# A change to a kernel

A Trainium2 kernel in Tile. Each change is traced through the code before it is run; then its result is given, and at the end why.

## The inputs

From the reference program:

~~~python
D_MODEL = 2048
BATCH = 1
SEQ = 512
DEPTH = 1
PLE_DIM = 256
A_HEADS = 16
A_KV_GROUPS = 4
A_REP = A_HEADS // A_KV_GROUPS
HEAD_DIM = 64
A_WIDTH = A_HEADS * HEAD_DIM
A_KV_WIDTH = A_KV_GROUPS * HEAD_DIM
CMP_LEN = 32
CMP_STRIDE = 16
CMP_RATIO = CMP_LEN // CMP_STRIDE
SEL_BLOCK = 64
SEL_TOP_N = 16
WINDOW = 512
Q_BLOCK = 128
FORCE_BONUS = 1000.0
B_WIDTH = D_MODEL // 2
B_GROUPS = 8
B_GROUP_DIM = B_WIDTH // B_GROUPS
B_CHUNK = 128
N_BRANCHES = 2
NEG = -1e30
EPS = 1e-6
IN_SPLITS = [A_WIDTH,
             6 * A_KV_WIDTH,
             3 * A_HEADS,
             A_WIDTH,
             2 * B_WIDTH,
             B_WIDTH,
             N_BRANCHES * D_MODEL]
IN_WIDTH = int(sum(IN_SPLITS))
SPLIT_IDX = [int(c) for c in np.cumsum(IN_SPLITS)[:-1]]
kernel_name = "hybrid_nsa_gmlp_gated_block"
_drawn_inputs = setup_inputs
def setup_inputs(seed: int = 0) -> dict:
    key = jax.random.key(seed)
    ks = jax.random.split(key, 24)
    f32 = jnp.float32
    nrm = lambda k, shape, sc: jax.random.normal(k, shape, f32) * sc
    L = DEPTH
    return {
        "x": nrm(ks[0], (BATCH, SEQ, D_MODEL), 1.0),
        "p": nrm(ks[1], (DEPTH, BATCH, SEQ, PLE_DIM), 1.0),
        "norm_g": 1.0 + nrm(ks[2], (L, D_MODEL), 0.05),
        "w_in": nrm(ks[3], (L, D_MODEL, IN_WIDTH), D_MODEL ** -0.5),
        "cmp_pe_k": nrm(ks[4], (L, CMP_LEN, HEAD_DIM), 0.1),
        "cmp_w1_k": nrm(ks[5], (L, CMP_LEN, HEAD_DIM, HEAD_DIM), (CMP_LEN * HEAD_DIM) ** -0.5),
        "cmp_w2_k": nrm(ks[6], (L, HEAD_DIM, HEAD_DIM), HEAD_DIM ** -0.5),
        "cmp_pe_v": nrm(ks[7], (L, CMP_LEN, HEAD_DIM), 0.1),
        "cmp_w1_v": nrm(ks[8], (L, CMP_LEN, HEAD_DIM, HEAD_DIM), (CMP_LEN * HEAD_DIM) ** -0.5),
        "cmp_w2_v": nrm(ks[9], (L, HEAD_DIM, HEAD_DIM), HEAD_DIM ** -0.5),
        "ln_v_g": 1.0 + nrm(ks[10], (L, B_WIDTH), 0.05),
        "ln_v_b": nrm(ks[11], (L, B_WIDTH), 0.02),
        "sgu_w": nrm(ks[12], (L, B_GROUPS, B_CHUNK, B_CHUNK), B_CHUNK ** -0.5),
        "sgu_b": 1.0 + nrm(ks[13], (L, B_GROUPS, B_CHUNK), 0.05),
        "w_up_a": nrm(ks[14], (L, A_WIDTH, D_MODEL), A_WIDTH ** -0.5),
        "w_up_b": nrm(ks[15], (L, B_WIDTH, D_MODEL), B_WIDTH ** -0.5),
        "w_out": nrm(ks[16], (L, D_MODEL, D_MODEL), D_MODEL ** -0.5),
        "w_ple": nrm(ks[17], (L, PLE_DIM, D_MODEL), PLE_DIM ** -0.5),
        "w_ple_gate": nrm(ks[18], (L, D_MODEL, D_MODEL), D_MODEL ** -0.5),
        "final_g": 1.0 + nrm(ks[19], (D_MODEL,), 0.05),
    }
def setup_inputs(seed=0):
    import zlib
    import numpy as np
    out = dict(_drawn_inputs(seed))
    spreads = {}
    factors = {'norm_g': 2.693,
     'cmp_pe_k': 8.0,
     'cmp_w1_k': 4.451,
     'cmp_w2_k': 4.421,
     'cmp_pe_v': 21.044,
     'ln_v_g': 8.0,
     'ln_v_b': 33.621,
     'sgu_b': 6.026}
    for name, (base, spread) in spreads.items():
        noise = np.random.default_rng([zlib.crc32(name.encode()), seed]).standard_normal(out[name].shape)
        drawn = base * np.exp(spread * noise) if base else spread * noise
        out[name] = __import__('jax').numpy.asarray(drawn.astype(out[name].dtype))
    for name, factor in factors.items():
        out[name] = (out[name] * factor).astype(out[name].dtype)
    return out
~~~

## The kernel

This version passes the check below. Parts that the changes do not touch are left out, as marked.

~~~python
import math
from collections import deque
from contextlib import ExitStack
from functools import partial
import numpy as np
import concourse.bass as bass
import concourse.tile as tile
from concourse import mybir
from concourse._compat import with_exitstack
from concourse.masks import make_identity
F32 = mybir.dt.float32
F32R = mybir.dt.float32r
# ... lines 13 to 15 left out
AX = mybir.AxisListType
PSUM = bass.MemoryType.PSUM
P = 128
S = 512
D = 2048
TT = S // P
KT = D // P
# ... lines 23 to 26 left out
EPS = 1e-6
# ... lines 28 to 42 left out
def kernel_body(ctx: ExitStack, tc: tile.TileContext, x, p, norm_g, w_in,
# ... lines 44 to 61 left out
    nc.gpsimd.memset(eps_t, EPS)
# ... lines 63 to 67 left out
    nc.scalar.activation(warm, eps_t, AF.Sqrt)
# ... lines 69 to 86 left out
    def act_h(k, sl=slice(None)):
        return act_part("h", k, sl)
    def act_l(k, sl=slice(None)):
# ... lines 90 to 100 left out
    def high(hi, src, scale=None):
        if scale is None:
            nc.scalar.copy(hi, src)
        else:
            nc.scalar.mul(hi, src, scale)
    def low(hi, lo, src, scale=None):
        if scale is None:
            nc.vector.tensor_tensor(out=lo, in0=src, in1=hi.bitcast(F32), op=ALU.subtract)
        else:
            nc.vector.scalar_tensor_tensor(out=lo, in0=src, scalar=scale, in1=hi.bitcast(F32),
                                           op0=ALU.mult, op1=ALU.subtract)
    def split(hi, lo, src, scale=None, later=False):
        high(hi, src, scale)
        if later:
            deferred.append(lambda: low(hi, lo, src, scale))
        else:
            low(hi, lo, src, scale)
    jobs, subs, loads = [], [], []
    background = deque()
    rings = {"raw": 3, "b11": 4, "b12": 4}
    ring_loads = {tag: [] for tag in rings}
    last_sub, before = [], []
# ... lines 123 to 131 left out
    def add_job(job):
        jobs.append(job)
        if job.kind == "S":
# ... lines 135 to 142 left out
            for p, j in products(job.kt):
                last = {"7": ("b11",), "4": ("b12", "b21"), "3": ("b22",)}.get(p, ())
                for tag in last:
# ... lines 146 to 192 left out
    def split_to(i, more=1):
        while state["high"] < len(subs):
# ... lines 195 to 201 left out
            elif k >= job.kt - job.tail:
                hi = f_tiles["tail"]("h", k - job.kt + job.tail)
# ... lines 204 to 210 left out
        while state["low"] <= min(i, len(subs) - 1):
# ... lines 212 to 215 left out
            elif k >= job.kt - job.tail:
                pt[1] = f_tiles["tail"]("l", k - job.kt + job.tail)
# ... lines 218 to 223 left out
    def pop():
        state["due"] += state["pops"]
        while state["due"] >= 1:
            state["due"] -= 1
            if background:
                background.popleft()()
# ... lines 230 to 344 left out
    def evac_v(b):
        def f(ps):
            for t in range(TT):
                src = ps[t][:, :256].rearrange("p (g d) -> p g d", g=GROUPS)
                split(vt[:, b, t, :, 0:HD], vt[:, b, t, :, HD:], src)
                if b == 1:
                    nc.scalar.activation(gates[:, t], ps[t][:, 256:304], AF.Tanh, scale=0.5)
                    nc.vector.tensor_scalar(out=gates[:, t], in0=gates[:, t], scalar1=1.0, scalar2=0.5,
                                            op0=ALU.add, op1=ALU.mult)
# ... lines 354 to 368 left out
    def evac_za(ft):
        def f(ps):
# ... lines 371 to 376 left out
            nc.scalar.activation(t, ps, AF.Tanh, scale=0.5)
            def gate():
                nc.vector.scalar_tensor_tensor(out=t, in0=t, scalar=1.0, in1=ps, op0=ALU.add, op1=ALU.mult)
                for sl in halves:
                    nc.gpsimd.tensor_tensor(out=o32[:, ft, sl], in0=o32[:, ft, sl], in1=t[:, sl], op=ALU.mult)
# ... lines 382 to 406 left out
    dram = ctx.enter_context(tc.tile_pool(name="dram", bufs=1, space=bass.MemoryType.DRAM))
    spill = dram.tile([S, D], F32, name="spill")
# ... lines 409 to 423 left out
    for cg in range(4):
# ... lines 425 to 447 left out
    def block(t, c):
        return slice(t * P, t * P + P), slice(c, c + 512)
    def later(f):
        deferred.append(lambda: deferred.append(f))
    def evac_u(c):
        def f(ps):
            for t in range(TT):
# ... lines 455 to 457 left out
                nc.gpsimd.dma_start(u_dram[block(t, 512 * c)], o)
        return f
    def part_act(p, k, t):
        sl = slice(t * P, t * P + P)
# ... lines 462 to 468 left out
    def evac_quad(final, place=None, tiles=True):
        keep = {}
        def e(p, ps):
# ... lines 472 to 476 left out
            elif p in "372":
                other, row, c = {"3": ("6", 0, 512), "7": ("5", 2, 512), "2": ("1", 0, 0)}[p]
                for t in range(2):
                    o = keep[other][t]
                    if place:
                        o = place(row + t, c)
# ... lines 483 to 488 left out
            else:
                for t in range(2):
                    if place:
                        (final or nc.scalar.copy)(place(2 + t, 0), ps[t])
# ... lines 493 to 495 left out
    def final_vn(t, c, o, src):
        nc.scalar.activation(o, src, AF.Gelu_apprx_tanh)
        def rest():
            nc.vector.bn_stats(bst[:, t, c // 512], o)
            nc.gpsimd.dma_start(vn_dram[block(t, c)], o)
        later(rest)
    def final_zb(t, c, o, src):
        g = mix["pool"].tile([P, 512], F32, tag="v", name="g", bufs=2)
        nc.scalar.activation(g, src, AF.Tanh, scale=0.5)
        def rest():
            nc.vector.scalar_tensor_tensor(out=o, in0=g, scalar=1.0, in1=src, op0=ALU.add, op1=ALU.mult)
            nc.gpsimd.dma_start(zb_dram[block(t, c)], o)
# ... lines 508 to 516 left out
        return (oa_slot[p][:, i, k, t * P:t * P + P] for i in range(2))
    gate_dram = [dram.tile([S, D], F32, name=f"gate{n}") for n in range(2)]
    def final_gate(n, c0):
        def f(t, c, o, src):
            nc.scalar.activation(o, src, AF.Tanh, scale=0.5)
            nc.gpsimd.dma_start(gate_dram[n][block(t, c0 + c)], o)
        return f
    for q, (c, n) in enumerate(((0, 0), (0, 1), (1024, 0), (1024, 1))):
        add_job(Job(f"m{q}", "S", w_in, C_M + D * n + c, 512, KT, part_act, evac_quad(final_gate(n, c)),
                    (("o", "t", "s"), ("g", "t", "s"))[q % 2]))
    up_tiles = {}
    def gate_columns(n, cg):
        return gate_dram[n][:, 512 * cg:512 * cg + 512].rearrange("(t p) c -> p t c", p=P)
    def load_gate_a(cg):
        nc.gpsimd.dma_start(new_part("l", cg, F32), gate_columns(0, cg))
    def load_gate_b(cg):
        up_tiles[cg] = new_s4(cg - 1, F32) if cg in (1, 2) else new_x()
        nc.gpsimd.dma_start(up_tiles[cg], gate_columns(1, cg))
    kept = set()
    def place_up_a(t, c):
        cg = c // 512
        if cg not in kept:
            kept.add(cg)
            new_part("h", cg, F32)
        return parts_of["h"][cg][:, t]
    def gate_a(cg, t):
        o = parts_of["h"][cg][:, t]
        nc.vector.scalar_tensor_tensor(out=o, in0=parts_of["l"][cg][:, t], scalar=1.0, in1=o,
                                       op0=ALU.add, op1=ALU.mult)
    def evac_up(cg):
        def e(ps):
            g = up_tiles[cg]
            for t in range(TT):
                nc.vector.scalar_tensor_tensor(out=g[:, t], in0=g[:, t], scalar=1.0, in1=ps[t],
                                               op0=ALU.add, op1=ALU.mult)
                nc.gpsimd.tensor_tensor(out=g[:, t], in0=g[:, t], in1=parts_of["h"][cg][:, t], op=ALU.add)
        return e
    for i in range(2):
        add_job(Job(f"ua{i}", "S", w_up_a, 1024 * i, 512, 8, oa_act, evac_quad(None, lambda t, c, i=i: place_up_a(t, 1024 * i + c)),
                    (("o", "t", "s"), ("g", "t", "s"))[i]))
    for cg in range(4):
        add_job(Job(f"ub{cg}", "N", w_up_b, 512 * cg, 512, 8, ob_act, evac_up(cg), (ys, xs)[cg % 2]))
    x_tiles = {}
    x2_dram = dram.tile([S, D], F32, name="x2_d")
    x2t_dram = dram.tile([P, 2, 4, S], F32R, name="x2t_d")
    s3x_dram = dram.tile([P, 2, 8, 256], F32R, name="s3x_d")
    def add_x(cg, t, src):
        nc.vector.tensor_tensor(out=x_tiles[cg][:, t], in0=x_tiles[cg][:, t], in1=src, op=ALU.add)
    def evac_out(cg):
        def e(ps):
            for t in range(TT):
                add_x(cg, t, ps[t])
        return e
    for cg in range(2):
        add_job(Job(f"wo{cg}", "N", w_out, 512 * cg, 512, KT, h_act, evac_out(cg), (ys, xs)[cg]))
    add_job(Job("wo2", "S", w_out, 1536, 512, KT, part_act,
                evac_quad(lambda t, c, o, src: add_x(2 if c else 3, t, src), tiles=False), ("o", "t", "s"), c2=1024))
    f_tiles, x2_tiles, sg_tiles = {}, {}, {}
    ss = small[:, 48:64].rearrange("p (t c) -> p t c", t=TT)
    def place(tag, dtype):
        return actp.tile([P, 4, S], dtype, tag=tag, name="p_" + tag)
    def ple_add(cg, t, sg):
        nc.vector.scalar_tensor_tensor(out=sg, in0=sg, scalar=1.0, in1=ple_t[cg][:, t],
                                       op0=ALU.add, op1=ALU.mult)
        sl = x2_tiles[cg][:, t]
        nc.vector.scalar_tensor_tensor(out=sl, in0=sg, scalar=0.5, in1=sl, op0=ALU.mult, op1=ALU.add)
        return sl
    def evac_first(ps):
        sg_tiles[0] = new_x()
        for t in range(TT):
            nc.scalar.activation(sg_tiles[0][:, t], ps[t], AF.Tanh, scale=0.5)
    def final_sg(o, src):
        nc.scalar.activation(o, src, AF.Tanh, scale=0.5)
    def place_sg(t, c):
        cg = 2 if c else 1
        if cg not in sg_tiles:
            sg_tiles[cg] = place("h3" if c else "h2", F32)
        return sg_tiles[cg][:, t]
    def final_add(cg, t):
        sl = ple_add(cg, t, sg_tiles[cg][:, t])
        deferred.append(lambda: nc.scalar.activation(sg_tiles[cg][:, t], sl, AF.Square, accum_out=ss[:, t, cg:cg + 1]))
    def final_weigh(cg, t):
        sl = x2_tiles[cg][:, t]
        nc.gpsimd.tensor_tensor(out=sl, in0=sl, in1=f_tiles["fg"][:, 512 * cg:512 * cg + 512], op=ALU.mult)
    waiting = []
    def evac_last(ps, t):
        fg = f_tiles["fg"]
        if t == 0:
            f_tiles["rs"] = f_tiles["pool"].tile([P, TT, 2], F32, name="rs")
        r = f_tiles["rs"]
        sg = stream.tile([P, 512], F32, tag="hi", name="sg", bufs=4)
        nc.scalar.activation(sg, ps[t], AF.Tanh, scale=0.5)
        nc.scalar.activation(warm, eps_t, AF.Sqrt)
        nc.vector.tensor_reduce(out=r[:, t, 0:1], in_=ss[:, t, 0:3], axis=AX.X, op=ALU.add)
        nc.vector.tensor_scalar(out=r[:, t, 0:1], in0=r[:, t, 0:1], scalar1=1.0 / D, scalar2=EPS,
                                op0=ALU.mult, op1=ALU.add)
        sl = ple_add(3, t, sg)
        for f in waiting:
            f()
        waiting.clear()
        nc.scalar.activation(sg, sl, AF.Square, accum_out=ss[:, t, 3:4])
        last = t == TT - 1
        if last:
            nc.vector.tensor_tensor(out=sl, in0=sl, in1=fg[:, 1536:], op=ALU.mult)
        nc.scalar.activation(r[:, t, 1:2], ss[:, t, 3:4], AF.Sqrt, bias=r[:, t, 0:1], scale=1.0 / D)
        rs = r[:, t, 0:1]
        nc.vector.reciprocal(rs, r[:, t, 1:2])
        def put(cg):
            c = slice(512 * cg, 512 * cg + 512)
            rows, o = out[t * P:t * P + P, c], x2_tiles[cg][:, t]
            if not last:
                nc.vector.scalar_tensor_tensor(out=o, in0=o, scalar=rs, in1=fg[:, c], op0=ALU.mult, op1=ALU.mult)
                nc.sync.dma_start(rows, o)
            elif cg == 0:
                nc.scalar.mul(o, o, rs)
                nc.scalar.dma_start(rows, o)
            else:
                nc.vector.tensor_scalar(out=o, in0=o, scalar1=rs, scalar2=None, op0=ALU.mult)
                nc.sync.dma_start(rows, o)
        for cg in (0, 1, 2):
            put(cg)
        if t > 1:
            put(3)
        else:
            waiting.append(lambda: put(3))
        if not last:
            nc.scalar.activation(warm, eps_t, AF.Tanh)
    def gate_act(p, k, t):
        if p != "7":
            return part_act(p, k, t)
        sl = slice(t * P, t * P + P)
        return tuple(s3x[k // 4][:, k % 4, slice(sl.start + o, sl.stop + o)] for o in (0, 256))
    s3x = []
    add_job(Job("pg0", "N", w_ple_gate, 0, 512, KT, h_act, evac_first, zs))
    add_job(Job("pg1", "S", w_ple_gate, 512, 512, KT, gate_act, evac_quad(final_sg, place_sg), ("o", "s", "t")))
    add_job(Job("pg3", "N", w_ple_gate, 1536, 512, KT, h_act, evac_last, ("s", "s", "g", "g"), tail=8))
    run = gemm()
    with tc.tile_pool(name="xin", bufs=4, side="right") as xin:
        xt = [xin.tile([P, D], F32, tag="xt", name=f"xt{t}") for t in range(TT)]
        pl_in["out"] = xin.tile([P, 4, TT, 512], F32, name="ple", bufs=1)
        p_nat = xin.tile([P, TT, 256], F32, name="p_nat", bufs=1)
        pl_in["h"], pl_in["l"] = ob_h[:, 0:2], ob_l[:, 0:2]
        sq = ob_h[:, 4:8].rearrange("p f t -> p (f t)")
        g_row = xin.tile([KT, P], F32, name="g_row", bufs=1)
        g_col = xin.tile([P, KT], F32, name="g_col", bufs=1)
        st = xin.tile([P, TT, 2], F32, name="st", bufs=1)
        order = xin.tile([P, 1], F32, name="order", bufs=1)
        nc.sync.dma_start(p_nat, p.rearrange("(t p) c -> p t c", p=P))
        nc.gpsimd.dma_start(g_row, norm_g.rearrange("(k p) -> k p", p=P))
        load_to(2)
        for t in range(TT):
            nc.sync.dma_start(xt[t], x[t * P:t * P + P])
            if t == 1:
                load_to(3)
        spin = bank("o", "ps_spin")
        def keep_busy(n):
            for _ in range(n):
                nc.tensor.matmul(spin[:, :P], ident, ident, start=True, stop=True)
        def stats(t):
            nc.scalar.activation(sq, xt[t], AF.Square, accum_out=st[:, t, 0:1])
            nc.scalar.activation(st[:, t, 1:2], st[:, t, 0:1], AF.Sqrt, bias=eps_t, scale=1.0 / D)
        def scale(t):
            nc.vector.reciprocal(st[:, t, 0:1], st[:, t, 1:2])
            nc.vector.tensor_scalar(out=xt[t], in0=xt[t], scalar1=st[:, t, 0:1], scalar2=None, op0=ALU.mult)
        banks = {}
        def turn(k):
            b = banks[k] = bank("ssggssttoossttoo"[k], "ps_x")
            for t in range(TT):
                nc.tensor.transpose(b[:, t * P:t * P + P], xt[t][:, k * P:k * P + P], ident)
        def turned(k):
            split(act_h(k), act_l(k), banks[k], g_col[:, k:k + 1])
        keep_busy(8)
        state["more"] = 0
        for j in range(2):
            b = bank("t", "ps_p")
            for t in range(TT):
                nc.tensor.transpose(b[:, t * P:t * P + P], p_nat[:, t, j * P:j * P + P], ident)
            split(pl_in["h"][:, j], pl_in["l"][:, j], b)
            split_to(j, 0)
        split_to(3, 0)
        fill(8)
        b = bank("o", "ps_g")
        nc.tensor.transpose(b[:, :KT], g_row, ident[:KT, :KT])
        nc.vector.tensor_copy(g_col, b[:, :KT])
        for t in range(2):
            stats(t)
            scale(t)
        split_to(5, 0)
        stats(2)
        fill(8)
        scale(2)
        stats(3)
        split_to(7, 0)
        scale(3)
        nc.gpsimd.tensor_copy(order, st[:, 3, 0:1])
        fill(8)
        split_to(8, 0)
        for k in (0, 2):
            fill(2)
            turn(k)
            turn(k + 1)
            turned(k)
            turned(k + 1)
        fill(4)
        for cg in range(4):
# ... lines 722 to 755 left out
    with tc.tile_pool(name="cmp", bufs=1) as cmp:
# ... lines 757 to 773 left out
        for n in range(2):
# ... lines 775 to 781 left out
            for c in (slice(0, 8), slice(8, 16)):
                background.append(lambda n=n, c=c: split(w1t["h"][:, c, n], w1t["l"][:, c, n], w1r[n][:, c]))
        finish("vc1")
        while background:
# ... lines 786 to 810 left out
        nc.scalar.activation(t, y, AF.Tanh, scale=0.5)
        nc.vector.scalar_tensor_tensor(out=y, in0=t, scalar=1.0, in1=y, op0=ALU.add, op1=ALU.mult)
        for r in range(4):
            nc.vector.tensor_scalar(out=h[:, :, r], in0=y, scalar1=0.5, scalar2=None, op0=ALU.mult)
# ... lines 815 to 835 left out
    def scores(s):
# ... lines 837 to 841 left out
        for hh in range(2):
# ... lines 843 to 850 left out
            for j in range(len(br)):
                nc.vector.tensor_tensor_reduce(
                    out=pt[:, j * n:j * n + n], in0=o[:, j], in1=b0[:, 512 - n:], scale=-SLOPE[h], scalar=3.0e38,
                    op0=ALU.add, op1=ALU.min, accum_out=st[:, 0, j, hh:hh + 1])
            pts.append(pt)
        def exps():
            for hh in range(2):
                for j in range(len(br)):
                    sl = pts[hh][:, j * n:j * n + n]
                    nc.scalar.activation(sl, sl, AF.Exp, bias=st[:, 0, j, hh:hh + 1], scale=-1.0,
                                         accum_out=st[:, 1, j, hh:hh + 1])
        deferred.append(lambda: deferred.append(exps))
        prob[s] = (pts, st)
    def weigh(s):
# ... lines 865 to 867 left out
        nc.vector.reciprocal(st[:, 1, :nb], st[:, 1, :nb])
        gv = gates[:, i].rearrange("p (b h) -> p b h", b=3)[:, 1 + br[0]:1 + br[0] + nb, 2 * ft:2 * ft + 2]
        nc.vector.tensor_tensor(out=st[:, 0, :nb], in0=st[:, 1, :nb], in1=gv, op=ALU.mult)
        for hh in range(2):
            for j in range(nb):
                sl = pts[hh][:, j * n:j * n + n]
                nc.vector.tensor_scalar(out=sl, in0=sl, scalar1=st[:, 0, j, hh:hh + 1], scalar2=None, op0=ALU.mult)
# ... lines 875 to 900 left out
    def values(s, bi):
# ... lines 902 to 908 left out
        for e, (j, k) in enumerate(bl[bi]):
            w = vt[:, br[j], k, g]
            first = br[j] == 0 and bi == 0 and e == 0
            last = br[j] == 1 and bi == len(bl) - 1 and e == len(bl[bi]) - 1
            nc.tensor.matmul(o, w, hi[:, e * 256:e * 256 + 256], start=first, stop=False)
            nc.tensor.matmul(o, w, lo[:, e * 256:e * 256 + 256], start=False, stop=last)
        if i % 2 == 0 and br[-1] == 1 and bi == len(bl) - 1:
            fold(ft, i // 2)
    def fold(ft, hf):
# ... lines 918 to 925 left out
        def add():
# ... lines 927 to 929 left out
            if gated:
                nc.gpsimd.tensor_tensor(out=dst, in0=dst, in1=tf, op=ALU.mult)
# ... lines 932 to 946 left out
    def cmp_softmax(g):
# ... lines 948 to 953 left out
        def exps():
            for r in range(4):
                nc.scalar.activation(c[:, :, r], c[:, :, r], AF.Exp, scale=SLOPE[4 * g + r])
        def shift():
            nc.vector.tensor_tensor(out=c, in0=c, in1=c0.unsqueeze(2).to_broadcast([P, TT, 4, NCMP]), op=ALU.add)
            nc.vector.tensor_reduce(out=st[:, 0], in_=c, axis=AX.X, op=ALU.max)
# ... lines 960 to 964 left out
    def cmp_weigh(g):
        c, st = pct_t["c"]
        nc.vector.tensor_reduce(out=st[:, 0], in_=c, axis=AX.X, op=ALU.add)
        nc.vector.reciprocal(st[:, 0], st[:, 0])
        nc.vector.tensor_tensor(out=st[:, 1], in0=st[:, 0], in1=gates[:, :, 4 * g:4 * g + 4], op=ALU.mult)
        nc.gpsimd.tensor_tensor(out=c, in0=c, in1=st[:, 1].unsqueeze(3).to_broadcast([P, TT, 4, NCMP]), op=ALU.mult)
        nc.gpsimd.tensor_tensor(out=c[:, 0], in0=c[:, 0], in1=cm.unsqueeze(1).to_broadcast([P, 4, NCMP]), op=ALU.mult)
# ... lines 972 to 1117 left out
    for i in range(12):
        background.extend(oa_items[2 * i:2 * i + 2] + sum_items[i:i + 1])
# ... lines 1120 to 1135 left out
    for hf in range(2):
# ... lines 1137 to 1139 left out
        nc.vector.tensor_tensor(out=ws[hf], in0=b.rearrange("p (g t) -> p g t", g=4),
                                in1=tri.unsqueeze(1).to_broadcast([P, 4, P]), op=ALU.mult)
        nc.gpsimd.dma_start(ws_dram[:, 4 * hf:4 * hf + 4], ws[hf])
        fill(4)
    while background:
# ... lines 1145 to 1153 left out
    for c in range(4):
        background.extend(s4_chunk(c))
# ... lines 1156 to 1163 left out
    assert not background
    ln = {}
    def aggregate():
        for t in range(TT):
            nc.vector.bn_aggr(mv[:, t], bst[:, t])
        nc.scalar.activation(sd, mv[:, :, 1], AF.Sqrt, bias=eps_t)
        nc.vector.reciprocal(sd, sd)
# ... lines 1171 to 1174 left out
    def ln_load(t, c):
        ln[t, c] = mix["pool"].tile([P, 512], F32, tag="v", name="v", bufs=2)
        nc.gpsimd.dma_start(ln[t, c], vn_dram[block(t, c * 512)])
    def ln_affine(t, c):
        v = ln.pop((t, c))
        nc.vector.scalar_tensor_tensor(out=v, in0=v, scalar=mv[:, t, 0:1], in1=ln["g0"], op0=ALU.subtract, op1=ALU.mult)
        nc.vector.scalar_tensor_tensor(out=v, in0=v, scalar=sd[:, t:t + 1], in1=ln["g1"], op0=ALU.mult, op1=ALU.add)
        nc.gpsimd.dma_start(vl_dram[block(t, c * 512)], v)
    def nothing():
        pass
    def group(g):
# ... lines 1186 to 1197 left out
        def spatial():
# ... lines 1199 to 1201 left out
            def gate():
                u, z = (w[n].rearrange("p t c -> p (t c)") for n in "uz")
                nc.vector.scalar_tensor_tensor(out=u, in0=b, scalar=sgu_bt[:, g:g + 1], in1=u, op0=ALU.add, op1=ALU.mult)
                nc.vector.tensor_tensor(out=u, in0=u, in1=z, op=ALU.mult)
# ... lines 1206 to 1216 left out
        return [first, second] + 4 * [nothing] + [spatial, nothing, nothing, turn]
    background.append(aggregate)
    for c in range(2):
        background.append(lambda c=c: ln_rows(c))
        todo = [lambda t=t, c=c: ln_load(t, c) for t in range(2)]
        for t in range(TT):
            todo += [lambda t=t, c=c: ln_affine(t, c), nothing]
            if t < 2:
                todo.append(lambda t=t, c=c: ln_load(t + 2, c))
        background.extend(todo)
    for g in range(8):
        background.extend(group(g))
# ... lines 1229 to 1244 left out
    assert not background
# ... lines 1246 to 1263 left out
    for cg in range(3):
        load_gate_b(cg)
    def gate_up_a(cg):
        background.extend(lambda t=t: gate_a(cg, t) for t in range(TT))
# ... lines 1268 to 1279 left out
    for cg in range(4):
        finish(f"ub{cg}")
        assert not background
# ... lines 1283 to 1291 left out
    for c in range(4):
        background.extend(sum_chunk(c))
    state["pops"] = 0.7
    def columns(src, cg):
        return src[:, 512 * cg:512 * cg + 512].rearrange("(t p) c -> p t c", p=P)
    def load_x(cg, t):
        x_tiles[cg] = t
        nc.gpsimd.dma_start(t, columns(x, cg))
    def store_x2(cg):
        nc.gpsimd.dma_start(columns(x2_dram, cg), x_tiles[cg])
    def turn_x2(cg, banks, dest, n, third=None):
# ... lines 1303 to 1319 left out
                for i, t in enumerate((hi, lo)):
                    nc.gpsimd.dma_start(s3x_dram[:, i, k], t)
            def subtract():
                for i, b in enumerate(pair):
                    sub(o[:, i], b[:, lo_t], o[:, i])
                parts_later(hi, lo, o, store)
            deferred.append(subtract)
        return f
    def quad_places():
        o = quad["pool"].tile([P, 2, 256], F32, tag="hs", name="third", bufs=3)
        st = quad["pool"].tile([P, 2, S], F32R, tag="ls", name="stage", bufs=3)
        return o, st[:, :, lo_t], st[:, :, hi_t]
    def stream_places():
        return [stream.tile([P, 2, 256], dt, tag=tag, name="third", bufs=n)
                for dt, tag, n in ((F32, "lo", 3), (F32R, "hi", 4), (F32R, "lo", 3))]
    def stage(k, b):
        o = quad["pool"].tile([P, 2, S], F32R, tag="hs", name="x2t", bufs=3)
        split(o[:, 0], o[:, 1], b, later=True)
        deferred.append(lambda: nc.gpsimd.dma_start(x2t_dram[:, :, k], o))
    load_x(0, new_x())
    finish("wo0")
    store_x2(0)
    fill(6)
    turn_x2(0, "to", stage, 8, third_sum(quad_places))
    load_x(1, new_x())
    finish("wo1")
    assert not background
    store_x2(1)
    load_s3()
    fill(4 * 8)
    turn_x2(1, "gg", lambda k, b: split(ob_h[:, k], ob_h[:, 4 + k], b, later=True), 4,
            third_sum(stream_places))
    load_x(2, new_x())
    fill(4 * 6)
    load_x(3, new_s4(1, F32))
    fill(4 * 6)
    store_x2(2)
    x2_parts = {i: {0: new_part(i, 0)} for i in "hl"}
    for n, i in enumerate("hl"):
        nc.gpsimd.dma_start(x2_parts[i][0], x2t_dram[:, n])
    turn_x2(2, "gg", lambda k, b: split(ob_l[:, k], ob_l[:, 4 + k], b, later=True), 4)
    finish("wo2")
    for n, i in enumerate("hl"):
        x2_parts[i].update({1: ob_h[:, 4 * n:4 * n + 4], 2: ob_l[:, 4 * n:4 * n + 4], 3: new_part(i, 1)})
        parts_of[i].update(x2_parts[i])
    def x2_chunk(c, fourth):
        k1, k2 = slice(2 * c, 2 * c + 2), slice(2 * c + 8, 2 * c + 10)
        w = {}
        def s1():
            o = w["1"] = new_sum()
            add(o, act_h(k1, hi_t), act_h(k2, hi_t))
            add(o, o, act_l(k1, hi_t))
            add(o, o, act_l(k2, hi_t))
            parts_later(sum_part("5", k1, lo_t), sum_part("5", k1, hi_t), o, lambda: w.update(ready=True))
        def s2():
            o = w["2"] = new_sum()
            sub(o, w["1"], act_h(k1, lo_t))
            sub(o, o, act_l(k1, lo_t))
            parts_later(sum_part("6", k1, lo_t), sum_part("6", k1, hi_t), o)
        def s4():
            assert w["ready"]
            o = w["1"]
            sub(o, act_h(k2, lo_t), w["2"])
            add(o, o, act_l(k2, lo_t))
            parts_later(sum_part("3", k1, lo_t), sum_part("3", k1, hi_t), o)
        return [s1, s2] + fourth * [s4, nothing]
    sums_of["5"] = [place("h2", F32R), place("l2", F32R)]
    sums_of["6"] = [place("h3", F32R), place("l3", F32R)]
    sums_of["3"][0] = new_s4(0)
    background.extend(x2_chunk(0, True) + x2_chunk(1, True))
    state["pops"] = 0.8
    fill(10)
    store_x2(3)
    turn_x2(3, "os", lambda k, b: split(act_h(12 + k), act_l(12 + k), b, later=True), 8)
    sums_of["3"][1] = new_s4(1)
    background.extend(x2_chunk(2, False) + x2_chunk(3, False))
    finish("pg0")
    assert not background
    new_sum = partial(stream.tile, [P, 2, 256], F32, tag="lo", name="sum", bufs=3)
    background.extend(s4_chunk(2, new_sum) + s4_chunk(3, new_sum))
    state["pops"] = 0.5
    def load_x2(cg, t):
        x2_tiles[cg] = t
        nc.gpsimd.dma_start(t, columns(x2_dram, cg))
    def load_ple(cg, t):
        ple_t[cg] = t
        nc.gpsimd.dma_start(t, spilled(cg))
    fill(4 * 8)
    for q, tag in enumerate(("h2", "l2")):
        s3x.append(place(tag, F32R))
        for n in range(2):
            nc.gpsimd.dma_start(s3x[q][:, :, 256 * n:256 * n + 256], s3x_dram[:, n, 4 * q:4 * q + 4])
    fill(4 * 8)
    assert not background
    load_x2(0, place("l3", F32))
    load_ple(0, new_s4(0, F32))
    load_ple(2, new_s4(1, F32))
    fill(4 * 4)
    load_x2(2, place("l2", F32))
    background.extend(lambda t=t: final_add(0, t) for t in range(TT))
    finish("pg1")
    for _ in range(3):
        flush()
    ph_q.close()
    fq = f_tiles["pool"] = ctx.enter_context(tc.tile_pool(name="fq", bufs=1))
    tails = {i: fq.tile([P, 8, 512], F32R, name="t" + i) for i in "hl"}
    f_tiles["tail"] = lambda i, k: tails[i][:, k:k + 1]
    assert not background
    load_x2(1, fq.tile([P, TT, 512], F32, name="x2_1"))
    load_ple(1, fq.tile([P, TT, 512], F32, name="ple_1"))
    state["pops"] = 2
    def load_last():
        load_ple(3, new_s4(1, F32))
        load_x2(3, place("h3", F32))
    def load_weights():
        fg = f_tiles["fg"] = place("h2", F32).rearrange("p a s -> p (a s)")
        nc.gpsimd.dma_start(fg, bass.AP(tensor=final_g.tensor, offset=final_g.offset, ap=[[0, P], [1, D]]))
    background.extend(lambda t=t: final_add(2, t) for t in range(TT))
    background.extend([nothing, load_last])
    background.extend(lambda t=t: final_add(1, t) for t in range(TT))
    background.extend([nothing, nothing, load_weights])
    background.extend(lambda cg=cg: final_weigh(cg, TT - 1) for cg in range(3))
    finish("pg3")
_INS = ["x", "p", "norm_g", "w_in", "cmp_pe_k", "cmp_w1_k", "cmp_w2_k", "cmp_pe_v", "cmp_w1_v", "cmp_w2_v",
        "ln_v_g", "ln_v_b", "sgu_w", "sgu_b", "w_up_a", "w_up_b", "w_out", "w_ple", "w_ple_gate", "final_g"]
_OUTS = [((1, 512, 2048), "float32")]
def kernel(**inputs):
    import concourse.bacc as _bacc
    from concourse.bass_utils import run_bass_kernel_spmd as _run
    nc = _bacc.Bacc("TRN2", target_bir_lowering=False, num_devices=1)
    arrays, args = {}, []
    for name in _INS:
        a = np.ascontiguousarray(inputs[name])
        arrays[f"in_{name}_dram"] = a
        args.append(nc.dram_tensor(f"in_{name}_dram", a.shape, mybir.dt.from_np(a.dtype), kind="ExternalInput").ap())
    for i, (shape, dtype) in enumerate(_OUTS):
        dt = mybir.dt.from_np(np.dtype(dtype))
        args.append(nc.dram_tensor(f"out_{i}_dram", shape, dt, kind="ExternalOutput").ap())
    with tile.TileContext(nc) as tc:
        kernel_body(tc, *args)
    r = _run(nc, [arrays], core_ids=[0])
    return r.results[0]["out_0_dram"]
~~~

## The check

Each version is built for the chip and then run in the instruction-level simulator with its race detector on. The run must end, and the outputs must be finite and agree with the reference within bounds. A version can fail by a data race, a semaphore race, a deadlock, NaN or inf, wrong values, a read of memory that it has not written, or a refusal by the build. The simulator fills memory that was never written with NaN and refuses most reads of bytes that still belong to an earlier tile. Tile gives a tile its slot at its first write; tiles of one tag take their slots in the order in which the code first writes them, while other ready work may be reordered; a deadlock over slots is found when the kernel is built.

## Change 1, to the kernel above

~~~diff
--- before.py
+++ after.py
@@ -1400,7 +1400,7 @@
     state["pops"] = 0.5
     def load_x2(cg, t):
         x2_tiles[cg] = t
-        nc.gpsimd.dma_start(t, columns(x2_dram, cg))
+        nc.gpsimd.dma_start(t, columns(x2_dram, cg), accum_op=ALU.add)
     def load_ple(cg, t):
         ple_t[cg] = t
         nc.gpsimd.dma_start(t, spilled(cg))
~~~

### Trace

1. The diff has one hunk. In `load_x2`, `nc.gpsimd.dma_start(t, columns(x2_dram, cg))` gains `accum_op=ALU.add`. It touches the DRAM tensor `x2_dram` as source and the SBUF tile `t` as destination. No tag, shape, index, bank or explicit semaphore changes. The helper runs four times: cg 0, 2, 1, 3.

2. Is the operand legal for the engine? The issue is on `nc.gpsimd`. The Trainium skill's page on DMA bandwidth and descriptors ties per-element accumulate during DMA to SWDGE, which is the gpsimd path. `columns` gives `src[:, 512 * cg:512 * cg + 512].rearrange("(t p) c -> p t c", p=P)`, that is [128, 4, 512] of F32, since `x2_dram = dram.tile([S, D], F32, name="x2_d")`. The destinations are `place(tag, F32)`, [P, 4, S] = [128, 4, 512] F32, and `fq.tile([P, TT, 512], F32)`, the same shape. No cast or transpose is involved. Each destination element is named once, so the warning about repeated elements in one DMA does not apply. Legality closes on these shapes and dtypes.

3. What does the new access do? The same page says that an accumulating DMA reads its destination and writes it later. So the copy `t = x2` becomes `t = t + x2`, and the bytes of `t` become an input. Who writes them, under that tile, before the DMA?

4. First trip: `load_x2(0, place("l3", F32))`. `place` is `return actp.tile([P, 4, S], dtype, tag=tag, name="p_" + tag)`. The call makes a new tile of tag "l3", and the only lines between creation and the DMA are `x2_tiles[cg] = t`. No memset, copy or plain DMA fills it. The earlier holder of that tag is `sums_of["6"] = [place("h3", F32R), place("l3", F32R)]`, a different tile, written by the `parts_later(sum_part("6", ...))` chunks. The `bufs` of `actp` is in omitted lines. With one slot, the bytes are those of the old sum tile; with a spare slot, they are from another tile or unwritten. In every case this tile has written none of them.

5. Second trip: `load_x2(2, place("l2", F32))`. The tag was last taken by `s3x.append(place(tag, F32R))` for "l2", filled from `s3x_dram` and read by `gate_act` for product "7". Again the new tile has no earlier writer, and the DMA is its first access.

6. Third trip: `load_x2(1, fq.tile([P, TT, 512], F32, name="x2_1"))`. `fq` opens after `ph_q.close()`, with `bufs=1`. The tile is anonymous new space in that pool; the tails are separate tiles. Nothing writes `x2_1` before the DMA. Last trip, in `load_last`: `load_x2(3, place("h3", F32))`. "h3" was last named in `sg_tiles[cg] = place("h3" if c else "h2", F32)` for cg 2. The new tile likewise starts empty.

7. Could the intended sum be harmless, with zeros in the destination? No printed line zeroes any of the four tiles. Even with finite old bytes, `ple_add` reads `sl = x2_tiles[cg][:, t]` and adds the gate term to it, so the residue would enter `ss` and `out` through `put(cg)`. Values would be wrong if the read were let through; unwritten bytes would instead bring NaN.

8. Does the source side alter? `store_x2(cg)` writes `x2_dram` before each load in the code, and those dependences are unchanged. Is there a race against the old occupant? Tile gives the slot at the first write and releases earlier holders by all their accessors, so the slot handover still waits. That suspicion closes on the slot mechanism, but the handover orders the accesses without making the old contents belong to the new tile.

9. Does `ple_t` carry a similar fault? `load_ple` keeps the plain `nc.gpsimd.dma_start(t, spilled(cg))`, a pure write. `store_x2` is also untouched. Only the four loads read their destination.

10. Weighing: the read-before-write in step 4 is certain on every schedule and comes first, at `load_x2(0, ...)`; the wrong sums or NaN of step 7 come only downstream of it. A simulator that refuses reads of bytes of an earlier tile should stop at that accumulate. The forecast is failure by a read of memory the tile never wrote, with NaN or wrong values as the lesser alternatives.

Verdict before the run: it reads memory that it has not written, or goes out of bounds (chance of passing: 2 in 100).

### Result

The version read memory that it had not written, or went out of bounds.

~~~text
RuntimeError: Attempt to read data for sbuf tensor p_l3_12932 (id: 1925) accessed memory that's potentially conflicting with
  - p_l3_12243 (line 577, id: 1820)
~~~

## Trying a fix

Step 4 found this fault: the tile being read is `p_l3_12932` (id 1925), from `load_x2(0, place("l3", F32))`; line 577 and id 1820 belong to the earlier tile `p_l3_12243`. A repair must write zeros first, inside `load_x2`, which serves all four destinations.

~~~diff
--- before.py
+++ after.py
@@ -1401,4 +1401,5 @@
     def load_x2(cg, t):
         x2_tiles[cg] = t
+        nc.gpsimd.memset(t, 0.0)
         nc.gpsimd.dma_start(t, columns(x2_dram, cg), accum_op=ALU.add)
     def load_ple(cg, t):
~~~

The memset becomes the first write of each tile, so it takes the slot after the old tile's release and covers all [128, 4, 512] elements; the accumulate then adds x2 to zero. Tile orders the two by their overlap. No space is added, and the memset stands on the queue that already issued the load, so a new deadlock over slots is unlikely. The remaining risk is another objection to the accumulate itself, hidden so far. Chance of passing: 92 in 100.

The patched version passed the check.

The run confirms that the zeroed destinations satisfy the check for all four loads; it was not run on a chip. It cures the fault: each accumulate now reads zeros that its own tile holds, so `x2_tiles` receives x2. The accumulate is kept whole. What is given up is that each load must wait for a memset, for values that a plain load also gives. The try's "A repair must write zeros first" is too strict: that holds only for a repair in `load_x2` that keeps the accumulate and gives the plain load's values, since the printed plain load needs no zeros at all.

## Why change 1 failed

Two rules decide. By the check's text, most reads of bytes that still belong to an earlier tile are refused; by the page that step 3 uses, an accumulating DMA reads its destination. Before the change the load was a pure write, and that alone protected the four loads, whose tiles, three from `place` and one from `fq`, nothing has filled.

A chip would be harmed too (not run): the accumulate adds to whatever the destination holds, and `ple_add` carries the residue through `x2_tiles` into `out`.

The trace in hindsight. The forecast was right, and step 4 decided it. Step 4 left open whether the slot held an old tile's bytes, because the `bufs` of `actp` is left out; the message settles that they conflict with an older tile of the same name. Step 6 wrongly calls its first tile anonymous, since the code names it `x2_1`; nothing turned on that. Step 9's "Only the four loads read their destination" holds for the printed DMAs but cannot be tested on left-out lines. In the failing version the later loads of steps 5 and 6 and the wrong sums of step 7 were not reached. In the patched version all four loads ran, each on a zeroed tile, and no second fault showed.

To carry over. When a DMA gains an accumulate operation, treat its destination as an input and find the line that writes that same tile first; a tile just taken from a pool, on a reused tag or not, has none.
